# A change to a kernel

A Trainium2 kernel in raw Bass. Each change is traced through the code before it is run; then its result is given, and at the end why.

## The inputs

From the reference program:

~~~python
D_MODEL = 1024
BATCH = 1
SEQ = 256
DEPTH = 1
GRID_W = 64
CTX_LEN = 256
CHUNK = 128
RET_HEADS = 4
RET_DK = 128
RET_DV = 128
ML_HEADS = 4
ML_DH = 128
RET_W = RET_HEADS * RET_DK
RET_VW = RET_HEADS * RET_DV
ML_W = ML_HEADS * ML_DH
N_ML_GATES = 4 * ML_HEADS
FFN_HIDDEN = -((-8 * D_MODEL) // (3 * 256)) * 256
ROPE_BASE = 10000.0
EPS = 1e-6
IN_WIDTHS = (RET_W, RET_W, RET_VW, RET_VW, ML_W, ML_W, ML_W, ML_W, N_ML_GATES, D_MODEL, D_MODEL)
IN_COLS = sum(IN_WIDTHS)
DEPTH_2 = 2
NORM_EPS = 1e-6
NEG_INF = -1e30
A_HEADS = 8
A_KV_HEADS = 2
A_HEAD_DIM = 64
WINDOW = 128
A_BLOCK = 128
B_WIDTH = 512
B_GROUPS = 4
B_CHUNK = 128
C_HEADS = 8
C_Q_LORA = 384
C_KV_LORA = 256
C_NOPE = 64
C_ROPE = 32
C_V = 64
C_BLOCK = 128
D_WIDTH = 512
D_CONV = 3
N_EXPERTS = 16
EXPERT_FF = 1024
EC_FACTOR = 2
A_Q_W = A_HEADS * A_HEAD_DIM
A_KV_W = A_KV_HEADS * A_HEAD_DIM
EVEN_CTX_COLS = 2 * A_KV_W
EVEN_IN = EVEN_CTX_COLS + A_Q_W + 2 * B_WIDTH
EVEN_OUT = A_Q_W + B_WIDTH
def setup_inputs(seed=0):
    out = dict(first_inputs(seed))
    for name, value in second_inputs(seed + 1).items():
        if name != "x":
            out[name + "_2"] = value
    return out
def setup_inputs(seed=0):
    import zlib
    import numpy as np
    out = dict(_drawn_inputs(seed))
    spreads = {}
    factors = {'norm1_gain': 4.389,
     'norm2_gain': 7.098,
     'mod_b_2': 3.621,
     'norm2_g_2': 3.657,
     'ev_sink_2': 8.0,
     'ev_sgu_norm_g_2': 5.561,
     'ev_sgu_b_2': 2.891,
     'od_q_norm_g_2': 8.0,
     'od_w_uq_2': 2.916,
     'od_kv_norm_g_2': 8.0}
    for name, (base, spread) in spreads.items():
        noise = np.random.default_rng([zlib.crc32(name.encode()), seed]).standard_normal(out[name].shape)
        drawn = base * np.exp(spread * noise) if base else spread * noise
        out[name] = jnp.asarray(drawn.astype(out[name].dtype))
    for name, factor in factors.items():
        out[name] = (out[name] * factor).astype(out[name].dtype)
    return out
~~~

## The kernel

This version passes the check below. Parts that the changes do not touch are left out, as marked.

~~~python
from contextlib import ExitStack
import concourse.bass as bass
import numpy as np
from concourse import mybir
F32 = mybir.dt.float32
ACT = mybir.ActivationFunctionType
ALU = mybir.AluOpType
AX = mybir.AxisListType.X
P = 128
D = 1024
KD = D // P
N = 256
TC = N // P
# ... lines 14 to 18 left out
E = 16
CAP = 32
FF = 1024
AH = 8
# ... lines 23 to 27 left out
M_COS, M_SIN, M_SWAP, M_HI, M_LO, M_END = 0, 256, 512, 640, 768, 896
# ... lines 29 to 32 left out
V_LG, V_SINK, V_GB, V_END = 261, 269, 277, 278
# ... lines 34 to 154 left out
    for at, name in ((V_BADA, "b_ada"), (V_BM, "mod_b_2"), (V_N1, "norm1_gain"), (V_N2, "norm2_gain"),
                     (V_FG, "final_gain"), (V_C, "c"), (V_CC, "c_ctx"), (V_M1, "norm1_g_2"), (V_M2, "norm2_g_2"),
                     (V_FG2, "final_g_2"), (V_C2, "c_2"), (V_CC2, "c_ctx_2"), (V_EVB, "ev_sgu_b_2"),
                     (V_KV, "od_kv_norm_g_2"), (V_QN, "od_q_norm_g_2"), (V_CONV, "od_conv_w_2")):
# ... lines 159 to 186 left out
class Jobs:
# ... lines 188 to 191 left out
    def new(self, job, late=False):
        assert job not in self.place, job
        if late:
            b, self.next_late = self.next_late, 4 + (self.next_late - 3) % 4
        else:
            b, self.next_bank = self.next_bank, (self.next_bank + 1) % 8
        self.turns[b] += 1
        self.place[job] = (b, self.turns[b])
        return self.turns[b]
    def at(self, job):
        return self.place[job]
    def bank(self, job):
        return self.banks[:, self.at(job)[0], :]
    def is_free(self, job):
        b, turn = self.at(job)
        return self.drained[b], turn - 1
    def fills(self, job):
        return self.filled[self.at(job)[0]], 1
    def is_filled(self, job):
        b, turn = self.at(job)
        return self.filled[b], turn
    def is_drained(self, job):
        b, turn = self.at(job)
        return self.drained[b], turn
class Lane:
    def __init__(self, jobs, own, flag):
        self.jobs, self.own, self.flag = jobs, own, flag
        self.n, self.raised, self.last = 0, {}, None
    def steps(self):
        self.n += 1
        self.last = (self.own, self.n)
        return self.own, 1
    def raises(self, name):
        self.raised[name] = self.raised.get(name, 0) + 1
        self.last = (self.flag(name), self.raised[name])
        return self.flag(name), 1
    def frees(self, job):
        self.last = self.jobs.is_drained(job)
        return self.last[0], 1
def two_blocks(nc, t, widths, out):
    with ExitStack() as ctx:
# ... lines 233 to 235 left out
        def flag(name):
            if name not in semaphores:
                semaphores[name] = ctx.enter_context(nc.semaphore(name))
            return semaphores[name]
# ... lines 240 to 243 left out
        hT = ctx.enter_context(nc.sbuf_tensor("hT", [P, 2, KD, N], F32))
        const = sb("const", C_END)
        phase = sb("phase", R_END)
# ... lines 247 to 254 left out
        def carve(at, *shape):
            n = int(np.prod(shape))
            assert at + n <= 16384, (at, shape)
            v = arena[:, at:at + n]
            if len(shape) == 1:
                return v
            names = "abcd"[:len(shape)]
            return v.rearrange(f"p ({' '.join(names)}) -> p {' '.join(names)}",
                               **dict(zip(names[1:], shape[1:])))
# ... lines 264 to 268 left out
        hlat, hctx = hT[:, 0], hT[:, 1]
# ... lines 270 to 272 left out
        sink = vec[:, V_SINK:V_SINK + AH]
        neg_sink = small[:, 24:32]
# ... lines 275 to 283 left out
        att = small[:, 160:192].rearrange("p (a b) -> p a b", a=4)
# ... lines 285 to 308 left out
        ml = cT[:, 4:8, :].rearrange("p a b -> p (a b)").rearrange("p (c n) -> p c n", c=TC)
        yT = carve(4096, KD, N)
        sig_r, sig_m = hctx, carve(0, KD, N)
        merged = carve(6160, KD, N)
        f_g = carve(6160, KF, N)
# ... lines 314 to 323 stand in the diff
        o_k, o_q, o_v = carve(0, AH, 512), carve(4096, AH, N), carve(6144, 4, 512)
        o_ckv, o_cq, o_sq = carve(8192, 2, 512), carve(9216, 3, N), carve(9984, 2, 512)
        o_kr = carve(11008, 512)
        o_gb, o_gc, o_hh = (carve(11520 + 1024 * i, 4, N) for i in range(3))
        o_p = carve(8192, 2, 2, 512)
        o_pT = [carve(10240, 2, 4, P), carve(14592, 2, 4, P)]
        o_diag = carve(15616, 2, 2, P)
        o_cat = hctx
# ... lines 332 to 363 left out
        rws = [phase[:, 1024 + P * l:1024 + P * l + P].rearrange("p (k e) -> p k e", e=E) for l in range(DEPTH2)]
        blocks, at = [], 0
        for name, width, cols in widths:
            src = t["weights"][at:at + P * cols].rearrange("(p n) -> p n", p=P) if cols else None
            blocks.append((name, cols, src))
            at += P * cols
        index = {name: i for i, (name, _, _) in enumerate(blocks)}
        place, before, landed = {}, {}, {}
        holder, turns = [None] * SLOTS, [0] * SLOTS
        late = 0
        for i, (name, _, _) in enumerate(blocks):
# ... lines 375 to 394 left out
        jobs = Jobs(banks, filled, drained)
# ... lines 396 to 409 left out
        EVEN_TILES = [(s, j, c) for s in range(2) for j in range(4) for c in range(TC)]
# ... lines 411 to 415 left out
        def _(eng):
            mm = nc.tensor.matmul
            def used(name, job):
                last_job[name] = job
            def turn(job, pieces):
                o = jobs.bank(job)
                for at, src in pieces:
                    k = src.shape[0]
                    m = src.shape[1]
                    ins = nc.tensor.transpose(o[0:m, at:at + k], src, ident[0:k, 0:k])
                return ins
# ... lines 427 to 780 left out
            def conv_inputs(n, a):
# ... lines 782 to 787 left out
                project([(o[:, N * j:N * j + N],
                          [(w[:, k, P * (2 * a + j):P * (2 * a + j) + P], hlat[:, k, :])
                           for k in range(KD)]) for j in range(2)]).then_inc(*jobs.fills(job))
                used(n, job)
            def gate_product(g):
                job = f"em{g}"
                if jobs.new(job) > 1:
                    eng.wait_ge(*jobs.is_free(job))
                o = jobs.bank(job)
                project([(o[:, P * c:P * c + P], [(e_w[:, c, P * g:P * g + P], e_ws[:, g, :])])
                         for c in range(4)]).then_inc(*jobs.fills(job))
            def attention(tag, tiles, p, pT, diag, scores, values):
                T = len(tiles)
                for i in range(T + PV_BEHIND):
                    if i < T:
# ... lines 803 to 807 left out
                        for y in range(2):
                            job = f"{tag}_s{i}{y}"
                            a, b = scores(s, c, j, y)
                            mm(jobs.bank(job)[:, 0:b.shape[-1]], a, b, start=True, stop=True).then_inc(*jobs.fills(job))
                    if 2 <= i < T + 2:
                        n = i - 2
                        kc = 4 if tiles[n][0] == 0 else 2
                        eng.wait_ge(flag(f"diagonal_{tag}"), n + 1)
                        for y in range(2):
# ... lines 817 to 820 left out
                            for q in range(kc):
                                ins = mm(o[:, P * q:P * q + P], p[:, n % 2, y, P * q:P * q + P], diag[:, n % 2, y, :],
                                         start=True, stop=True)
                            ins.then_inc(*jobs.fills(job))
                    if i >= PV_BEHIND:
                        n = i - PV_BEHIND
                        s, j, c = tiles[n]
                        kc = 4 if s == 0 else 2
# ... lines 829 to 834 left out
                        for q in range(kc):
                            for y in range(2):
                                ins = mm(o[64 * y:64 * y + 64, P * c:P * c + P], values(s, q, j, y), pT[n % 2][:, y, q, :],
                                         start=(q == 0), stop=(q == kc - 1), skip_group_check=True)
                        if c == 0:
# ... lines 840 to 850 stand in the diff
            eng.wait_ge(*arrives("eq"))
            for j in range(2):
                if jobs.new(f"e_q{j}") > 1:
                    eng.wait_ge(*jobs.is_free(f"e_q{j}"))
                even_q(j, 1)
            k_ins, v_ins = even_kv(0)
            k_ins.then_inc(*jobs.fills("e_k"))
            v_ins.then_inc(*jobs.fills("e_v"))
            used("ekv", "e_v")
# ... lines 860 to 867 left out
            for n in ("ew", "eu"):
                if n == "eu":
                    eng.wait_ge(flag("even_consts_in"), 16)
                    swapA = phase[:, M_SWAP:M_SWAP + P]
# ... lines 872 to 875 left out
                    mm(o[:, 0:N], swapA, e_k[:, 0:N], start=True, stop=True).then_inc(*jobs.fills("esw0"))
                    for a in range(2):
# ... lines 878 to 881 left out
                        mm(o[:, :], swapA, e_q[:, 2 * a:2 * a + 2, 0:N], start=True, stop=True).then_inc(*jobs.fills(f"esw{a + 1}"))
# ... lines 883 to 895 left out
            eng.wait_ge(*jobs.is_drained("e_v"))
            def routing_bias(l, streams):
# ... lines 898 to 902 left out
                mm(jobs.bank(job)[:, 0:m], ones, bias_part[:, 0:m], start=True, stop=True).then_inc(*jobs.fills(job))
            def routing_round(l, streams, a):
                for s in streams:
# ... lines 906 to 911 left out
                    for j in range(2):
                        mm(o[32 * j:32 * j + 32, 0:N], router_w[:, 2 * a + j, :], (xT, cT)[s][:, 2 * a + j, :],
                           start=(a == 0), stop=(a == 3), skip_group_check=True)
                    for j in range(2):
                        ins = mm(o[64 + 32 * j:96 + 32 * j, 0:N], ones[:, 0:32], hT[:, s, 2 * a + j, :],
                                 start=(a == 0), stop=(a == 3), skip_group_check=True)
                    if a == 3:
                        ins.then_inc(*jobs.fills(job))
            def tokens_turned(l, s, c, a):
# ... lines 921 to 923 left out
                o = jobs.bank(job)
                for j in range(4):
                    ins = mm(o[:, P * j:P * j + P], (xT, cT)[s][:, 4 * a + j, P * c:P * c + P], ident,
                             start=True, stop=True)
                ins.then_inc(*jobs.fills(job))
# ... lines 929 to 936 stand in the diff
                for a in range(4):
                    job = f"eo{4 * b + a}"
                    if jobs.new(job) > 1:
                        eng.wait_ge(*jobs.is_free(job))
                    o = jobs.bank(job)
                    order = (4, 5, 6, 7, 0, 1, 2, 3)
                    for i, k in enumerate(order):
                        if b == 0 and a == 0:
                            if k >= 4:
                                eng.wait_ge(*jobs.is_drained(f"em{k - 4}"))
                            else:
                                eng.wait_ge(*jobs.is_drained(f"ea_o{k}"))
                                eng.wait_ge(*jobs.is_drained(f"ea_o{4 + k}"))
                        ins = mm(o[:, :], w[:, k, P * a:P * a + P], e_cat[:, k, :], start=(i == 0), stop=(i == 7))
# ... lines 951 to 956 left out
            def routed(l, streams):
# ... lines 958 to 961 left out
                for s in streams:
                    eng.wait_ge(*jobs.is_drained(f"rl{l}{s}"))
                    for c in range(TC):
                        n = 17 * (2 * s + c)
                        ins = mm(o[:, n:n + 17], router_part[s][:, P * c:P * c + P],
# ... lines 967 to 973 left out
                if jobs.new(f"at{l}") > 1:
                    eng.wait_ge(*jobs.is_free(f"at{l}"))
                turn(f"at{l}", [(P * c, affp[:, c, :]) for c in range(TC)]).then_inc(*jobs.fills(f"at{l}"))
# ... lines 977 to 981 left out
                turn(f"mk{l}", [(48 * c, mk[0:48, P * c:P * c + P]) for c in range(TC)]).then_inc(*jobs.fills(f"mk{l}"))
# ... lines 983 to 1019 left out
            def experts(l, G):
# ... lines 1021 to 1028 left out
                for e in range(E):
# ... lines 1030 to 1062 left out
                    for half, w in stage_in(2):
                        for k in range(4):
                            kk = 4 * half + k
                            for q in range(G):
                                ins = mm(banks[M * q:M * q + M, 3, 0:W], gT[:, kk % (W // P), kk // (W // P), :],
                                         w[:, k, W * q:W * q + W], start=(kk == 0), stop=(kk == 7),
                                         skip_group_check=True)
# ... lines 1070 to 1094 left out
            for j in range(3):
# ... lines 1096 to 1098 left out
                project([(o[:, 0:N], [(w[:, k, P * j:P * j + P], hlat[:, k, :]) for k in range(KD)])]).then_inc(*jobs.fills(f"ocq{j}"))
# ... lines 1100 to 1107 left out
            mm(o[64:96, 0:N], phase[64:96, M_SWAP + 64:M_SWAP + 96], o_kr[64:96, 0:N], start=True, stop=True).then_inc(*jobs.fills("osk"))
# ... lines 1109 to 1249 left out
        def _(eng):
# ... lines 1251 to 1273 left out
            def affine(s, L, c, which, hname):
                for k in range(KD // 2):
                    ins = A(hT[:, s, k, :], hT[:, s, k, :], ACT.Identity, scale=gainA[:, s, k:k + 1],
                            bias=shift_of(L, which, c, k))
                ins.then_inc(*act.raises(hname))
            def scale_shift(tag, s, L, c, which, hname):
                for a in range(4):
                    eng.wait_ge(flag(f"{tag}_divided{s}"), a + 1)
                    A(hT[:, s, 2 * a, :], hT[:, s, 2 * a, :], ACT.Identity, scale=gainA[:, s, 2 * a:2 * a + 1],
                      bias=shift_of(L, which, c, 2 * a)).then_inc(*act.raises(hname))
# ... lines 1284 to 1310 left out
            for i, s in enumerate((1, 0)):
# ... lines 1312 to 1315 left out
                if s == 1:
                    A(rC[0:64, :], rG[0:64, :], ACT.Exp, bias=neg_mc[0:64, :]).then_inc(*act.raises("row_exp"))
                else:
                    A(rG[0:64, :], rG[0:64, :], ACT.Exp, scale=-1.0).then_inc(*act.raises("row_exp"))
            for n, dst in (("rk", rkT), ("rv", rv), ("mk", mkT), ("mv", mv)):
                for c in range(TC):
                    if n == "rv":
                        eng.wait_ge(*jobs.is_filled(f"c_rv{c}"))
                        o = jobs.bank(f"c_rv{c}")
                        A(vc_r[:, c, :], o[:, :], ACT.Copy).then_inc(*act.frees(f"c_rv{c}"))
                    if n == "mv":
                        eng.wait_ge(*jobs.is_filled(f"c_mv{c}"))
                        o = jobs.bank(f"c_mv{c}")
                        A(vc_m[:, c, :, 0:P], o[:, :].rearrange("p (h d) -> p h d", h=HEADS), ACT.Copy).then_inc(*act.frees(f"c_mv{c}"))
                for c in range(TC):
# ... lines 1331 to 1333 left out
                    if n[1] == "k":
                        A(flat(dst[:, 2 * c:2 * c + 2, :]), o[:, :], ACT.Copy, scale=HD_SCALE).then_inc(*act.frees(job))
                    elif n == "rv":
                        A(rv[:, c, :], o[:, :], ACT.Copy).then_inc(*act.frees(job))
                    else:
                        A(mv[:, c, :, 0:P], o[:, :].rearrange("p (h d) -> p h d", h=HEADS), ACT.Copy).then_inc(*act.frees(job))
# ... lines 1340 to 1344 left out
            for h in range(HEADS):
                A(decay[:, h, 0:N], phase[:, R_TS:R_TS + N], ACT.Exp, scale=lg[:, h:h + 1]).then_inc(*act.steps())
# ... lines 1347 to 1350 left out
            for n, dst in (("rq", rqT), ("mq", mqT)):
                for c in range(TC):
                    eng.wait_ge(*jobs.is_filled(f"x_{n}{c}"))
                    o = jobs.bank(f"x_{n}{c}")
                    A(flat(dst[:, 2 * c:2 * c + 2, :]), o[:, :], ACT.Copy).then_inc(*act.frees(f"x_{n}{c}"))
# ... lines 1356 to 1364 left out
            def ret_decays(h):
# ... lines 1366 to 1369 left out
                for d in range(2):
                    eng.wait_ge(*act.last)
                    A(q_ret[:, h % 2, d, :], phase[:, (R_T1, R_TR)[d]:(R_T1, R_TR)[d] + N], ACT.Exp,
                               scale=lg[:, 4 * d + h:4 * d + h + 1]).then_inc(*act.raises("ret_decay"))
            def gate_copy(h):
                job = f"bg{h // 2}{h % 2}"
                eng.wait_ge(*jobs.is_filled(job))
                A(flat(sig_r[:, 2 * h:2 * h + 2, :]), jobs.bank(job)[:, :], ACT.Copy).then_inc(*act.frees(job))
            def ml_exps(h):
                if h >= 2:
                    eng.wait_ge(*jobs.is_filled(f"mo{h - 2}1"))
                for d in range(2):
# ... lines 1382 to 1385 left out
                    A(q_ml[:, h % 2, d, :], o[:, 0:N], ACT.Exp, scale=-1.0,
                                bias=mc_rep[:, 32 * d + h:32 * d + h + 1]).then_inc(*act.frees(job))
                    A(p_ml[:, h % 2, d, :], p_ml[:, h % 2, d, :], ACT.Exp, scale=-1.0).then_inc(*act.raises("ml_weighted"))
# ... lines 1389 to 1404 left out
            for m, y in enumerate((ret, ml)):
# ... lines 1406 to 1409 left out
                for c in range(TC):
                    for h in range(HEADS):
                        i = 8 * m + 4 * c + h
                        eng.wait_ge(*act.last)
                        A(x_junk, y[:, c, P * h:P * h + P], ACT.Square, accum_out=segs[:, i:i + 1]).then_inc(*act.steps())
                eng.wait_ge(*act.last)
                A(segs[:, 8 * m:8 * m + 8], segs[:, 8 * m:8 * m + 8], ACT.Sqrt, scale=1.0 / P, bias=eps).then_inc(*act.raises("head_std"))
# ... lines 1417 to 1424 left out
            for m in range(2):
                for a in range(2):
                    eng.wait_ge(*jobs.is_filled(f"yT{m}{a}"))
                    o = jobs.bank(f"yT{m}{a}")
                    A(flat(yT[:, 4 * m + 2 * a:4 * m + 2 * a + 2, :]), o[:, :], ACT.Copy).then_inc(*act.frees(f"yT{m}{a}"))
# ... lines 1430 to 1451 left out
            def attention(tag, tiles, p, pT, scale, with_sink):
                T = len(tiles)
                for i in range(T + 2):
                    if i >= 2:
                        n = i - 2
                        kc = 4 if tiles[n][0] == 0 else 2
                        if n >= 2:
                            if n % 2 == 0:
                                eng.wait_ge(flag(f"first_half_{tag}"), n // 2)
                            else:
                                eng.wait_ge(*jobs.is_filled(f"{tag}_o{(n - 2) // 2}"))
                        for y in range(2):
                            job = f"{tag}_t{n}{y}"
                            eng.wait_ge(*jobs.is_filled(job))
                            A(pT[n % 2][:, y, 0:kc, :], jobs.bank(job)[:, 0:P * kc].rearrange("p (k n) -> p k n", n=P),
                              ACT.Copy).then_inc(*act.frees(job))
                    if i < T:
                        s, j, c = tiles[i]
                        w = 512 if s == 0 else N
                        a = att[:, i % 4, :]
                        eng.wait_ge(flag(f"neg_max_{tag}"), i + 1)
                        if with_sink:
                            A(a[:, 6:8], a[:, 6:8], ACT.Exp).then_inc(*act.steps())
                        for y in range(2):
                            job = f"{tag}_s{i}{y}"
                            eng.wait_ge(*jobs.is_filled(job))
                            A(p[:, i % 2, y, 0:w], jobs.bank(job)[:, 0:w], ACT.Exp, bias=a[:, 2 + y:3 + y], scale=scale,
                              accum_out=a[:, 4 + y:5 + y]).then_inc(*act.frees(job))
                    if tag == "oa" and i in CONV_AT:
                        n, a = CONV_AT[i]
                        eng.wait_ge(*jobs.is_filled(f"{n}{a}"))
                        o = jobs.bank(f"{n}{a}")
                        A(flat(o_hh[:, 2 * a:2 * a + 2, :]), o[:, :], ACT.Copy).then_inc(*act.frees(f"{n}{a}"))
# ... lines 1485 to 1489 left out
            A(e_k, o[:, :], ACT.Copy).then_inc(*act.frees("e_k"))
            for j in range(4):
                eng.wait_ge(*jobs.is_filled(f"e_q{j}"))
                o = jobs.bank(f"e_q{j}")
                A(e_q[:, j, :], o[:, :], ACT.Copy).then_inc(*act.frees(f"e_q{j}"))
            for c in range(4):
                eng.wait_ge(*jobs.is_filled(f"ew{c}"))
                o = jobs.bank(f"ew{c}")
                A(e_w[:, c, :], o[:, :], ACT.Gelu_apprx_tanh, accum_out=lnst[:, c, 0:1]).then_inc(*act.frees(f"ew{c}"))
            for c in range(4):
                eng.wait_ge(*jobs.is_filled(f"eu{c}"))
                o = jobs.bank(f"eu{c}")
                A(e_u[:, c, :], o[:, :], ACT.Gelu_apprx_tanh).then_inc(*act.frees(f"eu{c}"))
# ... lines 1503 to 1509 stand in the diff
                for a in range(4):
                    for job in residuals[a]:
                        eng.wait_ge(*jobs.is_drained(job))
                    for s in streams:
                        A(hT[:, s, 2 * a:2 * a + 2], (xT, cT)[s][:, 2 * a:2 * a + 2], ACT.Square).then_inc(*act.raises("squares"))
                eng.wait_ge(*jobs.is_filled(f"rt{l}"))
                sums = jobs.bank(f"rt{l}")[:, 0:34 * ns].rearrange("p (g e) -> p g e", e=17)[:, :, 16]
                A(rms4[:, 0:2 * ns], sums, ACT.Sqrt, scale=1.0 / D, bias=eps).then_inc(*act.raises("std"))
                eng.wait_ge(flag("logits"), l + 1)
                eng.wait_ge(*act.last)
                A(logit[:, 0:32 * ns], logit[:, 0:32 * ns], ACT.Exp).then_inc(*act.raises("router_exp"))
                eng.wait_ge(flag("rstd"), l + 1)
                for s in streams:
                    for c in range(TC):
                        for a in range(2):
                            job = f"th{l}{s}{c}{a}"
                            eng.wait_ge(*jobs.is_filled(job))
                            A(tokens_of[:, 2 * s + c, 512 * a:512 * a + 512], jobs.bank(job)[:, :], ACT.Copy,
                              scale=rstd4[:, 2 * s + c:2 * s + c + 1]).then_inc(*act.frees(job))
# ... lines 1529 to 1531 left out
            def gathered_by_act(l, s, half, kk):
# ... lines 1533 to 1535 left out
                for j in range(2):
                    k = 2 * kk + j
                    ins = A(gathered(l, s, half, k), o[:, N * j:N * j + N].rearrange("p (e m) -> p e m", e=8),
                            ACT.Identity, scale=gainA[:, s, k:k + 1], bias=shift_of(1 + l, 3, s, k))
                ins.then_inc(*act.frees(job))
            def experts(l, G):
                W = FF // G
                streams = ((0, 1), (0,))[l]
                for e in range(E):
# ... lines 1545 to 1551 left out
                    A(x_gT[:, 0:W], banks[:, 2, 0:W], ACT.Copy).then_inc(flag("expert_gatedT"), 1)
# ... lines 1553 to 1561 left out
                    for q in range(G // 2):
                        ins = A(y_of(0, g)[CAP * i:CAP * i + CAP, W * q:W * q + W],
                                banks[P // G * q:P // G * q + CAP, 3, 0:W], ACT.Copy)
                    if G == 2:
                        ins = A(y_of(1, g)[CAP * i:CAP * i + CAP, 0:W], banks[32:64, 3, 0:W], ACT.Copy)
# ... lines 1567 to 1575 left out
            for j in range(2):
                eng.wait_ge(*jobs.is_filled(f"ock{j}"))
                o = jobs.bank(f"ock{j}")
                A(o_ckv[:, j, :], o[:, :], ACT.Copy).then_inc(*act.frees(f"ock{j}"))
            eng.wait_ge(*jobs.is_filled("okr"))
            o = jobs.bank("okr")
            A(o_kr[64:96, :], o[64:96, :], ACT.Copy).then_inc(*act.frees("okr"))
            eng.wait_ge(*act.last)
            A(o_sq[:], o_ckv[:], ACT.Square).then_inc(*act.raises("sq_kv"))
            for j in range(3):
                eng.wait_ge(*jobs.is_filled(f"ocq{j}"))
                o = jobs.bank(f"ocq{j}")
                A(o_cq[:, j, :], o[:, 0:N], ACT.Copy).then_inc(*act.frees(f"ocq{j}"))
            for a in range(2):
                eng.wait_ge(*jobs.is_filled(f"ogb{a}"))
                o = jobs.bank(f"ogb{a}")
                A(flat(o_gb[:, 2 * a:2 * a + 2, :]), o[:, :], ACT.Copy).then_inc(*act.frees(f"ogb{a}"))
# ... lines 1593 to 1595 left out
            A(o[:, :], o[:, :], ACT.Sqrt, scale=1.0 / 256, bias=eps).then_inc(*act.raises("std"))
# ... lines 1597 to 1601 left out
            A(o[:, 0:N], o[:, 0:N], ACT.Sqrt, scale=1.0 / 384, bias=eps).then_inc(*act.raises("std"))
            for a in range(4):
                eng.wait_ge(*jobs.is_filled(f"ok{a}"))
                o = jobs.bank(f"ok{a}")
                A(o_k[0:64, 2 * a, :], o[0:64, :], ACT.Copy).then_inc(*act.steps())
                A(o_k[0:64, 2 * a + 1, :], o[64:128, :], ACT.Copy).then_inc(*act.frees(f"ok{a}"))
            for c in range(4):
                eng.wait_ge(*jobs.is_filled(f"ov{c}"))
                o = jobs.bank(f"ov{c}")
                A(o_v[:, c, :], o[:, :], ACT.Copy).then_inc(*act.frees(f"ov{c}"))
            for a in range(4):
                eng.wait_ge(*jobs.is_filled(f"oq{a}"))
                o = jobs.bank(f"oq{a}")
                A(flat(o_q[0:96, 2 * a:2 * a + 2, :]), o[0:96, :], ACT.Copy).then_inc(*act.frees(f"oq{a}"))
            for a in range(2):
                eng.wait_ge(*jobs.is_filled(f"ogc{a}"))
                o = jobs.bank(f"ogc{a}")
                A(flat(o_gc[:, 2 * a:2 * a + 2, :]), o[:, :], ACT.Copy).then_inc(*act.frees(f"ogc{a}"))
# ... lines 1620 to 1627 left out
        def _(eng):
            dve = Lane(jobs, flag("dve_done"), flag)
            V = nc.vector
            TT, TS, STT = V.tensor_tensor, V.tensor_scalar, V.scalar_tensor_tensor
            stds_seen = [0]
            def mod_evac(l, b):
# ... lines 1634 to 1637 left out
                TT(mod[:, 0, 4 * b:4 * b + 4, :], o[:, 0:8].rearrange("p (c s) -> p c s", s=2),
                             columns(vec[:, v:v + 4], 2), ALU.add).then_inc(*dve.frees(f"modT_{l}{b}"))
            def mod_sum(l, b):
                g, at = mod_place[l, b]
# ... lines 1642 to 1656 left out
            def mods_placed(g):
# ... lines 1658 to 1662 left out
                bias = vec[:, v:v + 4 * n]
# ... lines 1664 to 1673 left out
            def gains(s, L, c, which, gain):
                eng.wait_ge(*dve.last)
                STT(gainA[:, s, :], mod[:, L, KD * which:KD * which + KD, c], 1.0, vec[:, gain:gain + KD], ALU.add, ALU.mult).then_inc(*dve.steps())
            def reciprocal_rms(job, width=N):
# ... lines 1678 to 1681 left out
                V.reciprocal(o, o).then_inc(*dve.steps())
# ... lines 1683 to 1758 left out
            def gate_rows(s, which):
                eng.wait_ge(*jobs.is_filled(f"gates{s}"))
                o = jobs.bank(f"gates{s}")
                for y, r in enumerate((rI, rF)):
                    src = o[64 * y:64 * y + 64, 0:N]
                    bias = gate_bias[64 * y:64 * y + 64, :]
# ... lines 1765 to 1858 left out
            for i, (n, x) in enumerate((("rk", rkT), ("rq", rqT))):
                for a in range(2):
# ... lines 1861 to 1864 left out
                    TT(o[:, :].rearrange("p (j n) -> p j n", j=2), o[:, :].rearrange("p (j n) -> p j n", j=2), over(phase[:, R_SIN:R_SIN + N], 2), ALU.mult).then_inc(*dve.steps())
                    eng.wait_ge(flag("rope_cos"), 2 * i + a + 1)
                    eng.wait_ge(*dve.last)
                    TT(flat(x[:, 2 * a:2 * a + 2, :]), flat(x[:, 2 * a:2 * a + 2, :]), o[:, :], ALU.add).then_inc(*dve.frees(job))
# ... lines 1869 to 1915 left out
            def ml_out(h):
                for c in range(TC):
# ... lines 1918 to 1926 left out
                    V.reciprocal(dn[:, i, :], dn[:, i, :]).then_inc(*dve.steps())
# ... lines 1928 to 1931 left out
                    STT(y, o[:, 129:257], dn[:, i, 1:2], y, ALU.mult, ALU.add).then_inc(*dve.frees(job))
# ... lines 1933 to 1942 left out
            for m, y in enumerate((ret, ml)):
                eng.wait_ge(flag("head_std"), m + 1)
                eng.wait_ge(*dve.last)
                V.reciprocal(segs[:, 8 * m:8 * m + 8], segs[:, 8 * m:8 * m + 8]).then_inc(*dve.steps())
# ... lines 1947 to 1981 left out
            for b in range(KD):
                eng.wait_ge(*jobs.is_filled(f"fo{b}"))
                o = jobs.bank(f"fo{b}")
                STT(xT[:, b, :], o[:, 0:N], mod[:, 0, 40 + b, 0:1], xT[:, b, :], ALU.mult, ALU.add).then_inc(*dve.frees(f"fo{b}"))
# ... lines 1986 to 1994 left out
            def sgu_variance():
# ... lines 1996 to 1998 left out
                for c in range(4):
                    eng.wait_ge(*dve.last)
                    TS(e_w[:, c, :], e_w[:, c, :], lnst[:, c, 1:2], None, ALU.add).then_inc(*dve.steps())
                    eng.wait_ge(*dve.last)
                    STT(e_cat[:, 0, :], e_w[:, c, :], 1.0, e_w[:, c, :], ALU.mult, ALU.mult, accum_out=lnst[:, c, 2:3]).then_inc(*dve.steps())
                raise_after("sgu_var")
            def sgu_scaled():
                eng.wait_ge(flag("gain_in"), 16)
                eng.wait_ge(flag("sgu_std"), 1)
                eng.wait_ge(*dve.last)
                V.reciprocal(lnst[:, :, 3], lnst[:, :, 2]).then_inc(*dve.steps())
                for c in range(4):
                    eng.wait_ge(*dve.last)
                    STT(e_w[:, c, :], e_w[:, c, :], lnst[:, c, 3:4], e_gain, ALU.mult, ALU.mult).then_inc(*dve.raises("sgu_v"))
            def gated_unit(g):
                eng.wait_ge(*jobs.is_filled(f"em{g}"))
                o = jobs.bank(f"em{g}")
                o3 = o[:, :].rearrange("p (c n) -> p c n", c=4)
                if g == 0:
                    eng.wait_ge(flag("bias_in"), 16)
                eng.wait_ge(*dve.last)
                TT(o3, o3, over(e_bias[:, g, :], 4), ALU.add).then_inc(*dve.steps())
                eng.wait_ge(*dve.last)
                TT(e_cat[:, 4 + g, :], o[:, :], e_u[:, g, :], ALU.mult).then_inc(*dve.frees(f"em{g}"))
            def attention(tag, tiles, scale, mask, with_sink, diag, dst):
                T = len(tiles)
                for i in range(T + PV_BEHIND + 1):
                    if i > PV_BEHIND and (i - PV_BEHIND) % 2 == 0:
                        g = (i - PV_BEHIND) // 2 - 1
# ... lines 2028 to 2035 stand in the diff
                        a = att[:, i % 4, :]
                        for y in range(2):
                            eng.wait_ge(*jobs.is_filled(f"{tag}_s{i}{y}"))
                            o = jobs.bank(f"{tag}_s{i}{y}")
                            if mask and s == 0:
                                at, m = mask[c]
                                eng.wait_ge(*dve.last)
                                TT(o[:, at:at + P], o[:, at:at + P], m, ALU.add).then_inc(*dve.steps())
                            eng.wait_ge(*dve.last)
                            V.tensor_reduce(a[:, y:y + 1], o[:, 0:w], AX, ALU.max).then_inc(*dve.steps())
                        eng.wait_ge(*dve.last)
                        if with_sink:
                            STT(a[:, 2:4], a[:, 0:2], -scale, neg_sink[:, j:j + 5:4], ALU.mult, ALU.min).then_inc(*dve.steps())
                            eng.wait_ge(*dve.last)
                            TT(a[:, 6:8], a[:, 2:4], sink[:, j:j + 5:4], ALU.add).then_inc(*dve.raises(f"neg_max_{tag}"))
                        else:
                            TS(a[:, 2:4], a[:, 0:2], -scale, None, ALU.mult).then_inc(*dve.raises(f"neg_max_{tag}"))
                    if 1 <= i <= T:
                        n = i - 1
                        a = att[:, n % 4, :]
                        for y in range(2):
                            eng.wait_ge(*jobs.is_drained(f"{tag}_s{n}{y}"))
                        if with_sink:
                            eng.wait_ge(*dve.last)
                            TT(a[:, 4:6], a[:, 4:6], a[:, 6:8], ALU.add).then_inc(*dve.steps())
                        eng.wait_ge(*dve.last)
                        V.reciprocal(a[:, 0:2], a[:, 4:6]).then_inc(*dve.steps())
                        if n >= 2:
# ... lines 2064 to 2071 stand in the diff
            o = jobs.bank("e_v")
            V.tensor_copy(flat(e_v), o[:, :]).then_inc(*dve.frees("e_v"))
            eng.wait_ge(flag("even_consts_in"), 16)
            cosA, sinA = phase[:, M_COS:M_COS + N], phase[:, M_SIN:M_SIN + N]
            def rope_sum(job, x, j, count, name, rows=slice(0, P)):
# ... lines 2077 to 2088 left out
                TT(x, x, o2, ALU.add).then_inc(*dve.frees(job))
                raise_after(f"rope_{name}")
            rope_sum("esw0", e_k[:, 0:N], 1, 1, "even")
            for a in range(2):
                rope_sum(f"esw{a + 1}", e_q[:, 2 * a:2 * a + 2, 0:N], 2, a + 2, "even")
# ... lines 2094 to 2101 stand in the diff
                eng.wait_ge(flag("router_in"), 16)
                for s in streams:
                    gains(s, L, s, 4, V_M2 + 8 * l)
                for s in streams:
                    eng.wait_ge(*dve.last)
# ... lines 2107 to 2109 left out
                    ins = V.tensor_reduce(bias_part[:, E * s:E * s + E], shifted_w[:, s].rearrange("p k e -> p e k"), AX, ALU.add)
# ... lines 2111 to 2118 left out
            for n in range(KD):
                eng.wait_ge(*jobs.is_filled(f"eo{n}"))
                o = jobs.bank(f"eo{n}")
                for s, x in enumerate((xT, cT)):
                    ins = STT(x[:, n, :], o[:, N * s:N * s + N], mod[:, 1, 16 + n, s:s + 1], x[:, n, :],
                              ALU.mult, ALU.add)
# ... lines 2125 to 2127 left out
            def routed(l, streams):
# ... lines 2129 to 2141 left out
                bias = router_bias[:, 0:E * ns].rearrange("p (s e) -> p s e", e=E).unsqueeze(2).broadcast_to((P, ns, TC, E))
                V.reciprocal(rstd, rms4[:, 0:2 * ns]).then_inc(*dve.raises("rstd"))
# ... lines 2144 to 2146 left out
                TT(by_stream, by_stream, bias, ALU.add).then_inc(*dve.steps())
                eng.wait_ge(*dve.last)
                V.tensor_reduce(mxr, by_tile, AX, ALU.max).then_inc(*dve.steps())
# ... lines 2150 to 2153 left out
                V.tensor_reduce(mxr, by_tile, AX, ALU.add).then_inc(*dve.steps())
                eng.wait_ge(*dve.last)
                V.reciprocal(mxr, mxr).then_inc(*dve.steps())
# ... lines 2157 to 2160 left out
                eng.wait_ge(*jobs.is_filled(f"at{l}"))
                found = jobs.bank(f"at{l}")[0:48, 0:N]
                for r in range(CAP // 8):
# ... lines 2164 to 2167 left out
                    ins.then_inc(*(dve.frees(f"at{l}") if r == 0 else dve.steps()))
# ... lines 2169 to 2172 left out
                V.tensor_tensor_scan(counted[0:48, :], no[0:48, :], mk[0:48, :], 0.0, ALU.add, ALU.add).then_inc(*dve.steps())
# ... lines 2174 to 2177 left out
                def selected(s, half, c):
                    S = sel_of[2 * s][:, c, 256 * half:256 * half + 256].rearrange("p (e m) -> p e m", m=CAP)
                    at = 48 * c + 32 * s + 8 * half
# ... lines 2181 to 2259 left out
            V.reciprocal(o[:, :], o[:, :]).then_inc(*dve.steps())
# ... lines 2261 to 2272 left out
            V.reciprocal(o[:, 0:N], o[:, 0:N]).then_inc(*dve.steps())
# ... lines 2274 to 2286 left out
            TT(o_kr[64:96, 0:N], o_kr[64:96, 0:N], o[64:96, 0:N], ALU.add).then_inc(*dve.frees("osk"))
# ... lines 2288 to 2293 left out
            attention("oa", ODD_TILES, 96.0 ** -0.5, None, False, o_diag, o_cat)
# ... lines 2295 to 2303 left out
        def _(eng):
# ... lines 2305 to 2317 left out
            for i, (n, x) in enumerate((("rk", rkT), ("rq", rqT))):
                if n == "rq":
# ... lines 2320 to 2326 left out
                    G.tensor_tensor(left, left, right, ALU.add).then_inc(*pool.steps())
                    eng.wait_ge(*pool.last)
                    G.tensor_copy(right, left).then_inc(*pool.raises("decays_whole"))
                for a in range(2):
                    eng.wait_ge(*jobs.is_filled(f"swap_{n}{a}"))
                    eng.wait_ge(*pool.last)
                    G.tensor_tensor(x[:, 2 * a:2 * a + 2, :], x[:, 2 * a:2 * a + 2, :],
                                              over(phase[:, R_COS:R_COS + N], 2), ALU.mult).then_inc(*pool.raises("rope_cos"))
# ... lines 2335 to 2348 left out
            for n in range(KD):
                eng.wait_ge(*jobs.is_drained(f"up{n}"))
                G.tensor_tensor(merged[:, n, :], merged[:, n, :], sig_m[:, n, :], ALU.add).then_inc(*pool.raises("merged"))
            eng.wait_ge(flag("even_consts_in"), 16)
            cosA = phase[:, M_COS:M_COS + N]
            eng.wait_ge(*jobs.is_filled("esw0"))
            G.tensor_tensor(e_k[:, 0:N], e_k[:, 0:N], cosA, ALU.mult).then_inc(*pool.raises("cos_even"))
            for a in range(2):
# ... lines 2357 to 2362 stand in the diff
            eng.wait_ge(flag("kr_roped"), 1)
            eng.wait_ge(*pool.last)
            G.tensor_copy(o_k[64:96, 4:8, :], over(o_kr[64:96, :], 4)).then_inc(*pool.raises("kr_copied_by_pool"))
            for a in range(4):
                eng.wait_ge(*jobs.is_filled(f"osq{a}"))
# ... lines 2368 to 2375 left out
            for c in range(4):
# ... lines 2377 to 2381 left out
                G.tensor_tensor(out3[:, c, 1:N], out3[:, c, 1:N], o_hh[:, c, 0:N - 1], ALU.add).then_inc(*pool.steps())
# ... lines 2383 to 2385 left out
                G.tensor_tensor(out3[:, c, 0:N - 1], out3[:, c, 0:N - 1], o_hh[:, c, 1:N], ALU.add).then_inc(*pool.steps())
# ... lines 2387 to 2394 left out
def kernel(**inputs):
# ... lines 2396 to 2401 left out
    for name, a in named.items():
        arrays[f"in_{name}_dram"] = a
        t[name] = nc.dram_tensor(f"in_{name}_dram", a.shape, mybir.dt.from_np(a.dtype), kind="ExternalInput").ap()
# ... lines 2405 to 2409 left out
~~~

## The check

Each version is built for the chip and then run in the instruction-level simulator with its race detector on. The run must end, and the outputs must be finite and agree with the reference within bounds. A version can fail by a data race, a semaphore race, a deadlock, NaN or inf, wrong values, a read of memory that it has not written, or a refusal by the build. The simulator fills memory that was never written with NaN and refuses most reads of bytes that still belong to an earlier tile.

## Change 1, to the kernel above

~~~diff
--- before.py
+++ after.py
@@ -314,10 +314,10 @@
         f_sil = carve(12320, 2, N)
         e_k, e_q, e_v = carve(0, 512), carve(512, 4, 512), carve(2560, 4, P)
         e_u, e_w = carve(3072, 4, 512), carve(5120, 4, 512)
-        e_p = carve(7168, 2, 2, 512)
+        e_p = [carve(7168 + 1024 * i, 2, 512) for i in range(2)] + [
+            hlat.rearrange("p k n -> p (k n)")[:, 1024 * i:1024 * i + 1024].rearrange("p (y n) -> p y n", y=2) for i in range(2)]
         e_cat = carve(9216, KD, 512)
         e_pT = [carve(13312 + 1024 * i, 2, 4, P) for i in range(2)]
-        e_diag = hctx.rearrange("p k n -> p (k n)")[:, 0:512].rearrange("p (a y n) -> p a y n", a=2, y=2)
         e_bias = hctx.rearrange("p k n -> p (k n)")[:, 512:1024].rearrange("p (g n) -> p g n", g=4)
         e_gain = carve(15360, 512)
         e_ws = carve(15872, 4, P)
@@ -840,11 +840,6 @@
                             ins.then_inc(flag(f"first_half_{tag}"), 1)
                         else:
                             ins.then_inc(*jobs.fills(job))
-                    if tag == "ea" and 9 <= i < 13:
-                        if i == 9:
-                            eng.wait_ge(flag("sgu_v"), 4)
-                            eng.wait_ge(flag("ws_in"), 16)
-                        gate_product(i - 9)
                     if tag == "oa" and i in CONV_AT:
                         conv_inputs(*CONV_AT[i])
             sum_squares("e1", 0)
@@ -929,8 +924,53 @@
             def e_scores(s, c, j, y):
                 return (e_q[64 * y:64 * y + 64, j, N * s + P * c:N * s + P * c + P],
                         e_k[64 * y:64 * y + 64, N * s:512])
-            attention("ea", EVEN_TILES, e_p, e_pT, e_diag, e_scores,
-                      lambda s, q, j, y: e_v[:, 2 * s + q, 64 * y:64 * y + 64])
+            def even_scores(i):
+                s, j, c = EVEN_TILES[i]
+                for y in range(2):
+                    job = f"ea_s{i}{y}"
+                    if jobs.new(job) > 1:
+                        eng.wait_ge(*jobs.is_free(job))
+                for y in range(2):
+                    job = f"ea_s{i}{y}"
+                    a, b = e_scores(s, c, j, y)
+                    mm(jobs.bank(job)[:, 0:b.shape[-1]], a, b, start=True, stop=True).then_inc(*jobs.fills(job))
+            def even_turned(n):
+                kc = 4 if EVEN_TILES[n][0] == 0 else 2
+                for y in range(2):
+                    job = f"ea_t{n}{y}"
+                    eng.wait_ge(flag("even_normed"), 2 * n + y + 1)
+                    if jobs.new(job) > 1:
+                        eng.wait_ge(*jobs.is_free(job))
+                    turn(job, [(P * q, e_p[n % 4][:, y, P * q:P * q + P]) for q in range(kc)]).then_inc(*jobs.fills(job))
+            def even_values(n):
+                s, j, c = EVEN_TILES[n]
+                kc = 4 if s == 0 else 2
+                job = f"ea_o{n // 2}"
+                if c == 0 and jobs.new(job) > 1:
+                    eng.wait_ge(*jobs.is_free(job))
+                o = jobs.bank(job)
+                for y in range(2):
+                    eng.wait_ge(*jobs.is_drained(f"ea_t{n}{y}"))
+                for q in range(kc):
+                    for y in range(2):
+                        ins = mm(o[64 * y:64 * y + 64, P * c:P * c + P], e_v[:, 2 * s + q, 64 * y:64 * y + 64],
+                                 e_pT[n % 2][:, y, q, :], start=(q == 0), stop=(q == kc - 1), skip_group_check=True)
+                if c == 0:
+                    ins.then_inc(flag("first_half_ea"), 1)
+                else:
+                    ins.then_inc(*jobs.fills(job))
+            for i in range(len(EVEN_TILES) + 4):
+                if i < len(EVEN_TILES):
+                    even_scores(i)
+                if 0 <= i - 3 < len(EVEN_TILES):
+                    even_turned(i - 3)
+                if i >= 4:
+                    even_values(i - 4)
+                if 9 <= i < 13:
+                    if i == 9:
+                        eng.wait_ge(flag("sgu_v"), 4)
+                        eng.wait_ge(flag("ws_in"), 16)
+                    gate_product(i - 9)
             for b in range(2):
                 eng.wait_ge(*arrives(f"eo{b}"))
                 w = slot(f"eo{b}", 512)
@@ -1503,7 +1543,35 @@
             eng.wait_ge(flag("sgu_var"), 1)
             eng.wait_ge(*act.last)
             A(lnst[:, :, 2], lnst[:, :, 2], ACT.Sqrt, scale=1.0 / 512, bias=eps).then_inc(*act.raises("sgu_std"))
-            attention("ea", EVEN_TILES, e_p, e_pT, 64.0 ** -0.5, True)
+            def even_turned(n):
+                kc = 4 if EVEN_TILES[n][0] == 0 else 2
+                if n >= 2:
+                    if n % 2 == 0:
+                        eng.wait_ge(flag("first_half_ea"), n // 2)
+                    else:
+                        eng.wait_ge(*jobs.is_filled(f"ea_o{(n - 2) // 2}"))
+                for y in range(2):
+                    job = f"ea_t{n}{y}"
+                    eng.wait_ge(*jobs.is_filled(job))
+                    A(e_pT[n % 2][:, y, 0:kc, :], jobs.bank(job)[:, 0:P * kc].rearrange("p (k n) -> p k n", n=P),
+                      ACT.Copy).then_inc(*act.frees(job))
+            def even_exps(i):
+                w = 512 if EVEN_TILES[i][0] == 0 else N
+                a = att[:, i % 4, :]
+                eng.wait_ge(flag("neg_max_ea"), i + 1)
+                A(a[:, 6:8], a[:, 6:8], ACT.Exp).then_inc(*act.steps())
+                for y in range(2):
+                    job = f"ea_s{i}{y}"
+                    eng.wait_ge(*jobs.is_filled(job))
+                    A(e_p[i % 4][:, y, 0:w], jobs.bank(job)[:, 0:w], ACT.Exp, bias=a[:, 2 + y:3 + y], scale=64.0 ** -0.5,
+                      accum_out=a[:, 4 + y:5 + y]).then_inc(*act.frees(job))
+            for i in range(len(EVEN_TILES) + 3):
+                if i < len(EVEN_TILES):
+                    if i >= 4:
+                        eng.wait_ge(*jobs.is_filled(f"ea_t{i - 4}1"))
+                    even_exps(i)
+                if i >= 3:
+                    even_turned(i - 3)
             def routed(l, streams, residuals):
                 ns = len(streams)
                 eng.wait_ge(*act.last)
@@ -2028,8 +2096,6 @@
                         s, j, c = tiles[2 * g]
                         eng.wait_ge(*jobs.is_filled(f"{tag}_o{g}"))
                         V.tensor_copy(dst[:, j, N * s:N * s + N], jobs.bank(f"{tag}_o{g}")[:, 0:N]).then_inc(*dve.frees(f"{tag}_o{g}"))
-                    if tag == "ea" and 10 <= i < 14:
-                        gated_unit(i - 10)
                     if i < T:
                         s, j, c = tiles[i]
                         w = 512 if s == 0 else N
@@ -2064,8 +2130,6 @@
                             eng.wait_ge(*jobs.is_filled(f"{tag}_t{n - 2}1"))
                         eng.wait_ge(*dve.last)
                         TT(diag[:, n % 2, :, :], over(ident, 2), columns(a[:, 0:2], P), ALU.mult).then_inc(*dve.raises(f"diagonal_{tag}"))
-                    if tag == "ea" and i == 2:
-                        sgu_scaled()
             gains(0, 1, 0, 1, V_M1)
             scale_shift("e1", 0, xT, 1, 0, "h3_0_v")
             eng.wait_ge(*jobs.is_filled("e_v"))
@@ -2094,8 +2158,49 @@
             sgu_variance()
             eng.wait_ge(*dve.last)
             TS(neg_sink, sink, -1.0, None, ALU.mult).then_inc(*dve.steps())
-            attention("ea", EVEN_TILES, 64.0 ** -0.5,
-                      [(P, phase[:, M_HI:M_HI + P]), (0, phase[:, M_LO:M_LO + P])], True, e_diag, e_cat)
+            def even_maxima(i):
+                s, j, c = EVEN_TILES[i]
+                w = 512 if s == 0 else N
+                a = att[:, i % 4, :]
+                if i >= 4:
+                    eng.wait_ge(flag("even_normed"), 2 * (i - 3))
+                for y in range(2):
+                    eng.wait_ge(*jobs.is_filled(f"ea_s{i}{y}"))
+                    o = jobs.bank(f"ea_s{i}{y}")
+                    if s == 0:
+                        at, m = ((P, phase[:, M_HI:M_HI + P]), (0, phase[:, M_LO:M_LO + P]))[c]
+                        TT(o[:, at:at + P], o[:, at:at + P], m, ALU.add).then_inc(*dve.steps())
+                for y in range(2):
+                    o = jobs.bank(f"ea_s{i}{y}")
+                    eng.wait_ge(*dve.last)
+                    V.tensor_reduce(a[:, y:y + 1], o[:, 0:w], AX, ALU.max).then_inc(*dve.steps())
+                eng.wait_ge(*dve.last)
+                STT(a[:, 2:4], a[:, 0:2], -(64.0 ** -0.5), neg_sink[:, j:j + 5:4], ALU.mult, ALU.min).then_inc(*dve.steps())
+                eng.wait_ge(*dve.last)
+                TT(a[:, 6:8], a[:, 2:4], sink[:, j:j + 5:4], ALU.add).then_inc(*dve.raises("neg_max_ea"))
+            def even_reciprocals(n):
+                a = att[:, n % 4, :]
+                for y in range(2):
+                    eng.wait_ge(*jobs.is_drained(f"ea_s{n}{y}"))
+                eng.wait_ge(*dve.last)
+                TT(a[:, 4:6], a[:, 4:6], a[:, 6:8], ALU.add).then_inc(*dve.steps())
+                eng.wait_ge(*dve.last)
+                V.reciprocal(a[:, 0:2], a[:, 4:6]).then_inc(*dve.raises("even_reciprocals"))
+            def even_outputs(g):
+                s, j, c = EVEN_TILES[2 * g]
+                eng.wait_ge(*jobs.is_filled(f"ea_o{g}"))
+                V.tensor_copy(e_cat[:, j, N * s:N * s + N], jobs.bank(f"ea_o{g}")[:, 0:N]).then_inc(*dve.frees(f"ea_o{g}"))
+            for i in range(len(EVEN_TILES) + 5):
+                if i < len(EVEN_TILES):
+                    even_maxima(i)
+                if 1 <= i <= len(EVEN_TILES):
+                    even_reciprocals(i - 1)
+                if i >= 6 and i % 2 == 0:
+                    even_outputs((i - 6) // 2)
+                if 10 <= i < 14:
+                    gated_unit(i - 10)
+                if i == 2:
+                    sgu_scaled()
             raise_after("att_out_even")
             def router_scaled(l, streams):
                 L = 1 + l
@@ -2357,6 +2462,12 @@
                 eng.wait_ge(*jobs.is_filled(f"esw{a + 1}"))
                 x = e_q[:, 2 * a:2 * a + 2, 0:N]
                 G.tensor_tensor(x, x, over(cosA, 2), ALU.mult).then_inc(*pool.raises("cos_even"))
+            for n, (s, j, c) in enumerate(EVEN_TILES):
+                w = 512 if s == 0 else N
+                eng.wait_ge(flag("even_reciprocals"), n + 1)
+                for y in range(2):
+                    p = e_p[n % 4][:, y, 0:w]
+                    G.tensor_scalar(p, p, att[:, n % 4, y:y + 1], None, ALU.mult).then_inc(*pool.raises("even_normed"))
             eng.wait_ge(flag("odd_consts_in"), 16)
             eng.wait_ge(*jobs.is_filled("osk"))
             G.tensor_tensor(o_kr[64:96, 0:N], o_kr[64:96, 0:N], cosA[64:96, :], ALU.mult).then_inc(*pool.raises("cos_kr"))
~~~

### Trace

Step 1. Hunks in order.
- Carving: `e_p` becomes four [P, 2, 512] buffers. Two lie in arena 7168..9215 and two cover `hlat` (KD*N = 2048 columns, 1024 each). `e_diag` goes, and `e_bias` stays at `hctx` 512:1024.
- PE `attention`: the `gate_product` calls for "ea" leave it.
- PE call: replaced by `even_scores`, `even_turned`, `even_values` and a loop of 20 trips. Banks come from `jobs.new`; transposes read `e_p[n % 4]` after `even_normed`.
- ACT: replaced by `even_turned` and `even_exps`, 19 trips.
- DVE `attention`: `gated_unit` and `sgu_scaled` leave it.
- DVE call: replaced by `even_maxima`, `even_reciprocals`, `even_outputs`, 21 trips; raises `neg_max_ea` and `even_reciprocals`.
- Pool: 16 tiles times two in-place `tensor_scalar` on `e_p`, raising `even_normed`.

Step 2. Space and operands. Arena: 7168 + 1024 = 8192 and 8192 + 1024 = 9216, which is where `e_cat` starts. No overlap. In `hlat`, slices 0:1024 and 1024:2048 fill exactly 2048 columns. `e_bias` is in `hctx`, the other half of `hT`. The Pool operation reads and writes SBUF only, with a [P, 1] scalar from `att`; no PSUM operand appears, so the rule that GpSimd cannot touch PSUM is kept.

Step 3. Does writing `e_p[2]` into `hlat` overtake readers of the normalised input? ACT first writes it at tile 2, after `jobs.is_filled("ea_s20")`. On PE the even projections stand earlier in the program than the scores, and the Trainium skill's TensorE page states that matmuls start and complete in program order. So the fill of `ea_s20` follows those reads. Other readers of `hlat` may be in left-out lines. The later `Square` into `hT` waits for residual jobs to be drained, which come after the attention loop on PE. This closes on the printed lines.

Step 4. Reuse of the rotating buffers. Tile 4 writes `e_p[0]`: ACT waits `is_filled("ea_t01")`, raised by the last transpose of tile 0, and PE began that only after `even_normed` reached 2. Pool and PE are both finished with the slot. `att` slot 0 at tile 4: DVE waits `even_normed` at 2*(4-3) = 2, so Pool has read both reciprocals of tile 0. `e_pT[0]` at tile 2: ACT waits `first_half_ea` at 1, which `even_values(0)` raises. At tile 3 it waits `ea_o0` filled, raised by `even_values(1)`. These hold.

Step 5. The scalars. DVE's `even_reciprocals(n)` waits both score jobs drained, so the sums in `a[:, 4:6]` have landed, and the `Exp` on `a[:, 6:8]` precedes them on ACT. It then waits `dve.last` before each dependent operation. Pool waits `even_reciprocals` at n + 1. In `even_maxima`, each `tensor_reduce` waits `dve.last`, which covers the mask additions of both banks. No stale read is found.

Step 6. Bank order. `new` hands out `next_bank` and moves it by one modulo 8, so an ordinary job meets the bank of the job eight allocations earlier. Before the gates, and from trip 3 on, an even trip allocates two scores, two transposes and one output; an odd trip allocates four. An output allocated at even trip i meets the eighth allocation after it: trip i+1 takes four, trip i+2 takes two scores, then `ea_t{i-1}0` and `ea_t{i-1}1`. So it is the second transpose of trip i+2 that waits for the output to be drained. DVE drains output g in its trip 2g + 6, that is i + 2, after `even_maxima(i + 2)`. That needs only scores which PE issued earlier in the same trip. So the plain trips advance.

Step 7. What do the gates do to this spacing? Trips 9 to 12 each add `em0` to `em3`. Numbering from trip 8:
- trip 8: s8 at 0, 1; t5 at 2, 3; `ea_o2` at 4.
- trip 9: s9 at 5, 6; t6 at 7, 8; `em0` at 9.
- trip 10: s10 at 10, 11; t7 at 12, 13; `ea_o3` at 14 (`even_values(6)`, c = 0); `em1` at 15.
- trip 11: s11 at 16, 17; t8 at 18, 19; `em2` at 20 (`even_values(7)` has c = 1 and allocates nothing).
- trip 12: `ea_s120` at 21, `ea_s121` at 22.

Step 8. Early reuses in this stretch. Position 12 reuses 4, `ea_o2`: DVE trip 10 drains it after `even_maxima(10)`, whose scores at 10 and 11 are already issued. Positions 13 and 14 reuse s9, drained by `even_exps(9)`. Positions 15 and 16 reuse t6, drained in ACT trip 9. Position 17 reuses `em0`, which `gated_unit(0)` drains in DVE trip 10. Positions 18 and 19 reuse s10; 20 and 21 reuse t7, drained in ACT trip 10. All of these can be met.

Step 9. Position 22 reuses 14: `ea_s121` takes the bank of `ea_o3`. Inside `even_scores(12)` the first loop does `eng.wait_ge(*jobs.is_free(job))` for both y before any matmul of the second loop. PE therefore waits for `ea_o3` drained before it issues either `ea_s120` or `ea_s121`.
`ea_o3` is drained only by `even_outputs(3)`, run under `if i >= 6 and i % 2 == 0` with (i - 6) // 2 = 3, so i = 12. In DVE trip 12 `even_maxima(12)` comes first, because 12 < 16, and it begins with `eng.wait_ge(*jobs.is_filled("ea_s120"))`. That fill comes from the matmul PE has not issued.

Step 10. Can something break the cycle? The drained count of that bank is raised by `dve.frees("ea_o3")` alone for this turn. VectorE's queue is in order, so the copy cannot pass the wait ahead of it. The order of the two loops in `even_scores` also means that even `ea_s120`, whose bank is free, stays unissued. No `late` allocation stands between positions 14 and 22 in the printed loop, and no allocation there is conditional on data. The absolute starting bank does not matter, since only the distance of eight counts. The removed `gate_product` and `gated_unit` calls were moved, not duplicated, so no other drain exists.

Step 11. Weighing. No earlier race, bad operand or unwritten read appears in the printed lines. The cycle in trip 12 is met on every schedule: PE waits for DVE to drain `ea_o3`, and DVE waits for PE to fill `ea_s120`. Pool and ACT then stop behind them. The forecast is a deadlock.

Verdict before the run: it deadlocks (chance of passing: 3 in 100).

### Result

The version deadlocked.

~~~text
DeadlockException: Deadlock detected!
simulate(): machine quiescent with 28 timeline(s) still parked — deadlock:
  core 0 I-10752: parked on SemWait { wait: SyncWait { sync_type: semaphore, id: 228, ant_name: Some("even_reciprocals"), wait_mode: sem_ge_imm, wait_value: Some(12), wait_reg: None }, receive_overhead_ns: 35 }
  core 0 I-2294: parked on SemWait { wait: SyncWait { sync_type: semaphore, id: 110, ant_name: Some("psum_drained_2"), wait_mode: sem_ge_imm, wait_value: Some(28), wait_reg: None }, receive_overhead_ns: 29 }
[cut]
~~~

## Trying a fix

Step 9 found this. Pool's `even_reciprocals` wait for 12 is tile 11, whose reciprocal follows `even_maxima(12)`. The `psum_drained_2` wait for 28 is likely PE waiting for `ea_o3`; its engine is not named and the message is cut. `even_outputs` must precede `even_maxima`.

~~~diff
--- before.py
+++ after.py
@@ -2192,10 +2192,10 @@
                 V.tensor_copy(e_cat[:, j, N * s:N * s + N], jobs.bank(f"ea_o{g}")[:, 0:N]).then_inc(*dve.frees(f"ea_o{g}"))
             for i in range(len(EVEN_TILES) + 5):
+                if i >= 6 and i % 2 == 0:
+                    even_outputs((i - 6) // 2)
                 if i < len(EVEN_TILES):
                     even_maxima(i)
                 if 1 <= i <= len(EVEN_TILES):
                     even_reciprocals(i - 1)
-                if i >= 6 and i % 2 == 0:
-                    even_outputs((i - 6) // 2)
                 if 10 <= i < 14:
                     gated_unit(i - 10)
~~~

`ea_o3` is filled in PE trip 11, so the copy at the start of DVE trip 12 needs nothing from PE trip 12. Recounting positions 21 to 47 finds each reused bank drained by work already reachable, including `em1` to `em3` and `ea_o4`. The copy reads no fresh DVE result, and the last operation before `att_out_even` is unchanged. The remaining risk is a race or value fault, especially in `hlat`, that the deadlock hid. Chance of passing: 84 in 100.

The patched version passed the check.

The patched version passed, not run on a chip. The run confirms the cure: the copy of `ea_o3` no longer stands behind `even_maxima(12)`. The gate products and four `e_p` buffers stay. Given up is only that `even_maxima(i)` runs before that trip's output is copied. "`even_outputs` must precede `even_maxima`" is too strong, since other gate-product allocation could also break the cycle.

## Why change 1 failed

The deciding rule comes from the code: a reused bank's drain must not stand, in one engine's in-order stream, behind a wait for a matmul that PE holds back until that drain. `self.next_bank = (self.next_bank + 1) % 8` fixes the reuse distance. Before the change, the shared `attention` protected these lines: it had the output copy and `gated_unit` before `if i < T`.

A chip would be harmed too: the hang-debugging page of the Trainium skill lists unsatisfiable semaphore waits as a cause of kernel hangs (not run).

The trace in hindsight. The forecast of a deadlock was right, and step 9 decided it. Steps 7 and 8 hold on recount. One detail of step 9 is false: `even_maxima(12)` does not begin with the fill wait but with a wait for `even_normed` at 18. That wait concerns tile 8, whose reciprocals Vector raises in its trip 9, so it can be met and the cycle stands. Step 6 overlooks the same kind of wait where it says that `even_maxima(i + 2)` needs only scores: it also waits for `even_normed` of tile i - 2, whose reciprocals Vector raises in its trip i - 1, so the conclusion of that step is not changed.

Step 3 rested partly on left-out lines: other readers of `hlat` and the `residuals` lists. Its closing sentence, that this closes on the printed lines, therefore claims too much.

The patched version keeps the same `hlat` carving and Pool scaling, so those doubts close for the check. It also leaves `gated_unit` in its place, so moving the copy alone is enough.

To carry over. When a change re-orders a pipelined loop over rotating PSUM banks, count the reuse distance through every trip, those with extra allocations included, and check that the drain each reused bank awaits does not stand behind a wait for the very matmul being held back.
